# A change to a kernel

A Trainium2 kernel in Tile. Each change is traced through the code before it is run; then its result is given, and at the end why.

## The inputs

From the reference program:

~~~python
D_MODEL = 1024
BATCH = 1
SEQ = 512
DEPTH = 2
GRID_W = 64
CTX_LEN = 256
N_BRANCH = 4
BRANCH_W = 512
HY_CH = 512
HY_ORDER = 2
HY_BANDS = 16
HY_EMB = 1 + 2 * HY_BANDS
HY_FFN = 64
HY_MIN_DECAY = 3.07
HY_MAX_DECAY = 15.35
GA_HEADS = 4
GA_KV = 2
GA_HD = 128
ML_HEADS = 4
ML_HD = 128
ML_CHUNK = 64
ML_GATES = 2 * 2 * ML_HEADS
WA_HEADS = 8
WA_KV = 2
WA_HD = 64
WINDOW = 128
Q_BLOCK = 128
ROPE_BASE = 10000.0
D_FF = 4 * D_MODEL
EPS = 1e-6
NEG_INF = -1e30
HY_COLS = 3 * HY_CH
GA_COLS = (GA_HEADS + 2 * GA_KV) * GA_HD
ML_COLS = 4 * ML_HEADS * ML_HD + ML_GATES
WA_COLS = (WA_HEADS + 2 * WA_KV) * WA_HD
GATE_COLS = N_BRANCH * D_MODEL
N_IN = HY_COLS + GA_COLS + ML_COLS + WA_COLS + GATE_COLS
kernel_name = "hybrid_parallel_gated_diffusion_block"
_first_inputs = setup_inputs
_narrow_inputs = setup_inputs
~~~

The reference program's inputs, by name, type and shape:

~~~text
x: float32 [1, 512, 1024]
c: float32 [1, 1024]
ctx: float32 [1, 256, 1024]
c_ctx: float32 [1024]
w_mod: float32 [2, 1024, 6144]
b_mod: float32 [2, 6144]
ln1_g: float32 [2, 1024]
ln2_g: float32 [2, 1024]
w_in: float32 [2, 1024, 9488]
hy_conv_w: float32 [2, 3, 1536]
hy_conv_b: float32 [2, 1536]
hy_pe_w1: float32 [2, 33, 64]
hy_pe_b1: float32 [2, 64]
hy_freq: float32 [2, 2, 64]
hy_pe_w2: float32 [2, 64, 64]
hy_pe_b2: float32 [2, 64]
hy_pe_w3: float32 [2, 64, 2048]
hy_decay: float32 [2, 2048]
hy_skip: float32 [2, 2, 512]
ga_q_g: float32 [2, 128]
ga_k_g: float32 [2, 128]
ml_conv_w: float32 [2, 3, 1024]
ml_conv_b: float32 [2, 1024]
ml_gate_b: float32 [2, 16]
ml_norm_g: float32 [2, 512]
wa_sink: float32 [2, 8]
w_up: float32 [2, 4, 512, 1024]
w_out: float32 [2, 1024, 1024]
mlp_w1: float32 [2, 1024, 4096]
mlp_b1: float32 [2, 4096]
mlp_w2: float32 [2, 4096, 1024]
mlp_b2: float32 [2, 1024]
final_g: float32 [1024]
~~~

## The kernel

This version passes the check below. Parts that the changes do not touch are left out, as marked.

~~~python
import itertools
import math
from collections import deque
from contextlib import ExitStack
import numpy as np
import concourse.bass as bass
import concourse.tile as tile
from concourse import mybir
from concourse._compat import with_exitstack
F32 = mybir.dt.float32
F32R = mybir.dt.float32r
I32 = mybir.dt.int32
AF = mybir.ActivationFunctionType
ALU = mybir.AluOpType
AX = mybir.AxisListType
PSUM = bass.MemoryType.PSUM
DRAM = bass.MemoryType.DRAM
P = 128
D = 1024
KD = D // P
SEQ = 512
CTX = 256
TOT = SEQ + CTX
DEPTH = 2
EPS = 1e-6
NEG = -1e30
HY0, GA0, ML0, WA0, GT0 = 0, 1536, 2560, 4624, 5392
LAT = (0, SEQ)
CTXS = (SEQ, CTX)
NT, NS = 17, 8
LEAD = 7.0
MAGIC = 12582912.0
class Unit:
    def __init__(self, lab, body, pre=None, kind=None, end=False, after=0.0):
        self.lab, self.body, self.pre, self.kind, self.end, self.after = lab, body, pre, kind, end, after
        self.loaded = False
VROWS = [
# ... lines 38 to 41 left out
def host_constants():
# ... lines 43 to 52 left out
    pos = np.arange(SEQ)
# ... lines 54 to 64 left out
    for n in (SEQ, CTX):
        N = 2 * n
        bins = np.concatenate([np.arange(n // 2), n - 1 - np.arange(n // 2)])
        tt = np.arange(n // 2)
# ... lines 69 to 88 left out
def hybrid_block(ctx: ExitStack, tc: tile.TileContext, I, C, out, dbg=None, stop=None):
    nc = tc.nc
    dbg = dbg or {}
    cp = ctx.enter_context(tc.tile_pool(name="const", bufs=1))
    hp = ctx.enter_context(tc.tile_pool(name="hpool", bufs=1))
    rp = ctx.enter_context(tc.tile_pool(name="raw", bufs=4))
    wp = ctx.enter_context(tc.tile_pool(name="wsplit", bufs=6))
    sp = ctx.enter_context(tc.tile_pool(name="slots", bufs=1))
    tp = ctx.enter_context(tc.tile_pool(name="tiny", bufs=18))
    pp = ctx.enter_context(tc.tile_pool(name="psum", bufs=1, space=PSUM))
    dp = ctx.enter_context(tc.tile_pool(name="scratch", bufs=1, space=DRAM))
    cnt, ph, clk, last, busy = [0], ["pre"], [0.0], [None], [False]
    def uid(s):
        cnt[0] += 1
        return f"{ph[0]}__{s}_{cnt[0]}"
    def slot(dt=F32, name="s"):
        return sp.tile([P, TOT], dt, tag="t", name=uid(name), bufs=NT)
    def big(dt=F32, name="s"):
        return sp.tile([P, 1024], dt, tag="s", name=uid(name), bufs=NS)
    def tiny(w, name="t"):
        return tp.tile([P, w], F32, tag=f"t{w}", name=uid(name))
    def p2():
        return pp.tile([P, 1024], F32, tag="p2", name=uid("p2"), bufs=2)
    def p1():
        return pp.tile([P, 512], F32, tag="p1", name=uid("p1"), bufs=2)
    def pf1():
        return pp.tile([P, 512], F32, tag="m", name=uid("m"), bufs=2)
    def yslot():
        return sp.tile([P, TOT], F32R, tag="y", name=uid("y"), bufs=8)
    def fslot(name):
        return sp.tile([P, TOT], F32, tag="y", name=uid(name), bufs=8)
    def gslot():
        return sp.tile([P, TOT], F32, tag="g", name=uid("g"), bufs=4)
    def acc_tile(segs, filler=False):
        if filler:
            return [(t0, n, pf1()[:, :n]) for t0, n in segs]
        w, t = span(segs), p2()
        return [(w.start, w.stop - w.start, t[:, w])]
    def dram(shape, name):
        return dp.tile(shape, F32, tag=name, name=name)
    def dump(name, ap, dst=None):
        if name in dbg:
            nc.sync.dma_start(dbg[name] if dst is None else dst(dbg[name]), ap)
    def const(name, shape, src=None, dt=F32, eng=None):
        t = cp.tile(shape, dt, tag=name, name=name)
        if src is not None:
            (eng or nc.sync).dma_start(t, src)
        return t
    def ts(o, i, a, b, op0, op1=None, eng=None):
        if op1 is None:
            (eng or nc.vector).tensor_scalar(o, i, a, None, op0)
        else:
            (eng or nc.vector).tensor_scalar(o, i, a, b, op0, op1)
    def tt(o, a, b, op, eng=None):
        (eng or nc.vector).tensor_tensor(o, a, b, op)
    def stt(o, a, s, b, op0, op1):
        nc.vector.scalar_tensor_tensor(o, a, s, b, op0, op1)
    def act(o, i, f, bias=0.0, scale=1.0, accum=None):
        if accum is None:
            nc.scalar.activation(o, i, f, bias=bias, scale=scale)
        else:
            nc.scalar.activation(o, i, f, bias=bias, scale=scale, accum_out=accum)
    def low(H, L, src, heng=None, leng=None):
        if heng is nc.vector:
            nc.vector.tensor_copy(H, src)
        else:
            nc.scalar.copy(H, src)
        tt(L, src, H.bitcast(F32), ALU.subtract, eng=leng)
    def in_order(ins, cost):
        if last[0] is not None:
            tc.add_manual_dep(ins.ins, last[0].ins.name, mybir.DependencyInfo(
                mybir.DependencyClass.NoSync, mybir.DependencyReason.DATA), reason="order")
        last[0] = ins
        clk[0] += cost
    def mm(ps, a, b, start, stop_, pos=None):
        n = int(np.prod(ps.shape[1:]))
        if a.dtype == F32R:
            cost = n * (0.43e-3 if n >= 256 else 1.7e-3)
        else:
            cost = max(n * 1.7e-3, 0.214) if n > 2 else 0.47
        if pos is None:
            in_order(nc.tensor.matmul(ps, lhsT=a, rhs=b, start=start, stop=stop_), cost)
        else:
            in_order(nc.tensor.matmul(ps, lhsT=a, rhs=b, start=start, stop=stop_, tile_position=pos),
                     cost * ps.shape[0] / P)
    def mm3(ps, a, b, start, stop_):
        mm(ps, a[0], b[0], start, False)
        mm(ps, a[0], b[1], False, False)
        mm(ps, a[1], b[0], False, stop_)
    def tr(o, i):
        n = i.partition_size() if hasattr(i, "partition_size") else i.shape[0]
        in_order(nc.tensor.transpose(o, i, ident[:n, :n]), 0.109)
# ... lines 181 to 199 left out
    spec = {}
    for l, n in ((0, SEQ), (0, CTX), (1, SEQ)):
        spec[l, n] = dram([2, 4, n // P, 2, P, P], f"spec{l}_{n}")
# ... lines 203 to 207 left out
    def load_vectors(l):
        vt = cp.tile([P, 256], F32, tag=f"vec{l}", name=f"vec{l}")
        raw = [slot(name="vraw"), slot(name="vraw")]
        nc.vector.memset(raw[1][:, :P], 0.0)
        for nm, k in VROWS:
            b = vbase[nm]
            if nm.endswith("_gs"):
                src = I[nm[:-1]][l].rearrange("(h x f) -> h x f", h=2, x=2)
                for h in range(2):
                    for x in range(2):
                        d0 = h * 64 + (1 - x) * 32
                        nc.sync.dma_start(raw[b // P][b % P : b % P + 1, d0 : d0 + 32], src[h, x : x + 1, :])
                continue
            src = I[nm][l]
            if len(src.shape) == 2:
                src = src.rearrange("a (r c) -> (a r) c", c=P)
            else:
                src = src.rearrange("(r c) -> r c", c=P)
            o = 0
            while o < k:
                m = min(k - o, P - (b + o) % P)
                nc.sync.dma_start(raw[(b + o) // P][(b + o) % P : (b + o) % P + m, :P], src[o : o + m, :])
                o += m
        ps = p1()
        for j in range(2):
            tr(ps[:, j * P : (j + 1) * P], raw[j][:, :P])
        nc.vector.tensor_copy(vt, ps[:, :256])
        return vt
    def vcol(vt, nm, i=0):
        b = vbase[nm] + i
        return vt[:, b : b + 1]
    def rawtile():
        return rp.tile([P, 512], F32, tag="raw", name=uid("raw"))
    def whalf():
        return [wp.tile([P, 512], F32R, tag=f"w{x}", name=uid(f"w{x}")).rearrange("p (k n) -> p k n", k=4) for x in "HL"]
    def load(src):
        raw = rawtile().rearrange("p (k n) -> p k n", k=4)
        if callable(src):
            src(raw)
        else:
            nc.sync.dma_start(raw, src.rearrange("(k p) n -> p k n", p=P))
        H, L = whalf()
        low(H, L, raw, leng=nc.gpsimd)
        return H, L
    def wcols(src, x):
        return src[512 * x : 512 * x + 512]
    def proj(ps, halves, mov):
        last_ = len(halves) - 1
        for x, half in enumerate(halves):
            if half is None:
                continue
            H, L = half
# ... lines 260 to 266 left out
    def now(g):
        for lat in g:
            clk[0] += lat or 0.0
    def span(segs):
        a = min(s[0] for s in segs)
        b = max(s[0] + s[1] for s in segs)
        return slice(a, b)
    def rsqrt_cols(o, src, n, scale=1.0):
        a, y, t = tiny(8, "ra"), tiny(8, "ry"), tiny(8, "rt")
        A, Y, T = a[:, :n], y[:, :n], t[:, :n]
        ts(A, src, scale, EPS, ALU.mult, ALU.add)
        ts(Y.bitcast(I32), A.bitcast(I32), -0.5, float(0x5F3759DF), ALU.mult, ALU.add)
        ts(A, A, -0.5, None, ALU.mult)
        for i in range(3):
            tt(T, Y, Y, ALU.mult)
            tt(T, T, A, ALU.mult)
            stt(o if i == 2 else Y, T, 1.5, Y, ALU.add, ALU.mult)
    def bcast_cols(ps, cols, n):
        for j in range(n):
            mm(ps[:, j * P : (j + 1) * P], cols[:, j : j + 1].to_broadcast([P, P]), ident, True, True)
# ... lines 287 to 292 left out
    scp = const("scp", [P, KD, 32])
    nc.vector.memset(scp, 0.0)
    nc.vector.tensor_copy(scp[:, :, 0:2], pcc[:, 0:16].rearrange("p (v k) -> p k v", v=2))
    modT = [const(f"modT{l}", [P, 48, 2]) for l in range(DEPTH)]
    def mod_block(l, vt, j):
        S = {}
        def pre(b, x):
            def f():
                S[b, x] = rawtile().rearrange("p (k n) -> p k n", k=4)
                c0 = j * 512 + b * P
                nc.sync.dma_start(S[b, x], I["w_mod"][l][512 * x : 512 * x + 512, c0 : c0 + P].rearrange("(k p) n -> p k n", p=P))
            return f
        def body(b, x):
            if (b, x) == (0, 0):
                S["ps"] = pf1()
            ps, rv = S["ps"], S.pop((b, x))
            for g in range(4):
                mm(ps[32 * g : 32 * g + 32, b * P : (b + 1) * P], scp[:, 4 * x + g, :], rv[:, g, :],
                   x == 0, x == 1, pos=(0, 32 * g))
            if (b, x) == (3, 1):
                S["ev"] = gslot()
                nc.scalar.copy(S["ev"][:, :512], ps)
            yield 0.0
        def finish():
            pm = pf1()
            for b in range(4):
                mm(pm[:, b * 64 : (b + 1) * 64], S["ev"][:, b * P : (b + 1) * P], sel, True, True)
            bb = vbase["b_mod"] + 4 * j
            tt(modT[l][:, 4 * j : 4 * j + 4, :], pm[:, :256].rearrange("p (b n) -> p b n", b=4)[:, :, 0:2],
               vt[:, bb : bb + 4].unsqueeze(2).to_broadcast([P, 4, 2]), ALU.add)
            yield 0.0
        lab = f"mod{l}"
        us = [Unit(lab, body(b, x), pre(b, x), "r", end=(b, x) == (3, 1)) for b in range(4) for x in range(2)]
        return us, Unit(lab, finish(), end=True)
    def mod_scale(l, vt, which, gname):
        t = cp.tile([P, KD, 2], F32, tag=f"msc{l}{which}", name=f"msc{l}_{which}")
        g = vt[:, vbase[gname] : vbase[gname] + KD].unsqueeze(2).to_broadcast([P, KD, 2])
        stt(t, modT[l][:, which * 8 : which * 8 + 8, :], 1.0, g, ALU.add, ALU.mult)
        return t
    def rms_stat(xs, segs):
        w = span(segs)
        a = slot(name="ssq")
        for k in range(KD):
            if k == 0:
                act(a[:, w], xs[0][:, w], AF.Square)
# ... lines 338 to 343 left out
        ps = p1()
# ... lines 345 to 352 left out
    def norm_mod(xs, segs, sc, sh, hH, hL):
        pb = yield from rms_stat(xs, segs)
        w = span(segs)
        for k in range(KD):
            t, f = slot(name="nt"), slot(name="nf")
            tt(t[:, w], xs[k][:, w], pb[:, w], ALU.mult)
            for i, (t0, n) in enumerate(segs):
                v = 0 if t0 == 0 else 1
                q = slice(t0, t0 + n)
                act(hH[:, k, q], t[:, q], AF.Identity, bias=sh[:, k, v : v + 1], scale=sc[:, k, v : v + 1])
                ts(f[:, q], t[:, q], sc[:, k, v : v + 1], sh[:, k, v : v + 1], ALU.mult, ALU.add)
            tt(hL[:, k, w], f[:, w], hH[:, k, w].bitcast(F32), ALU.subtract)
        yield 4.0
    def conv3(u, ps, w0, w1, w2, b):
        cuts = []
        for t0, n, ap in ps:
            cuts += [(t0, n, ap)] if n <= 512 else [(t0, 512, ap[:, :512]), (t0 + 512, n - 512, ap[:, 512:])]
        for t0, n, ap in cuts:
            e = t0 + n
            act(u[:, t0:e], ap, AF.Identity, bias=b, scale=w1)
            stt(u[:, t0 + 1 : e], ap[:, : n - 1], w0, u[:, t0 + 1 : e], ALU.mult, ALU.add)
            stt(u[:, t0 : e - 1], ap[:, 1:], w2, u[:, t0 : e - 1], ALU.mult, ALU.add)
    rs_t = {}
    def sine(o, src, b, fr, n):
        a, r = fslot(name="sa"), fslot(name="sr")
        A, R = a[0:64, :n], r[0:64, :n]
        ts(A, src, b, fr, ALU.add, ALU.mult)
        ts(R, A, 1.0 / (2 * math.pi), MAGIC, ALU.mult, ALU.add)
        ts(R, R, MAGIC, None, ALU.subtract)
        c1 = 6.28125
        c2 = float(np.float32(2 * math.pi - c1))
        stt(A, R, -c1, A, ALU.mult, ALU.add)
        stt(A, R, -c2, A, ALU.mult, ALU.add)
        ts(A, A, 3.1415925, -3.1415925, ALU.min, ALU.max)
        act(o, A, AF.Sin)
    def filter_spectrum(l, n):
        kt, nb = n // P, n // 256
        zt, mw = fslot(name="zt"), fslot(name="mw")
        nc.sync.dma_start(zt[0:33, :n], C[f"zt{n}"])
        nc.sync.dma_start(mw[0:33, 0:64], I["hy_pe_w1"][l])
        nc.sync.dma_start(mw[0:64, 64:128], I["hy_pe_w2"][l])
        cols = tiny(8, "fcol")
        for j, src in enumerate((I["hy_pe_b1"][l], I["hy_pe_b2"][l], I["hy_freq"][l, 0], I["hy_freq"][l, 1])):
            nc.sync.dma_start(cols[0:64, j : j + 1], src.rearrange("(p o) -> p o", o=1))
        ps = pf1()
        mm(ps[0:64, :n], mw[0:33, 0:64], zt[0:33, :n], True, True)
        h1 = fslot(name="h1")
        sine(h1[0:64, :n], ps[0:64, :n], cols[0:64, 0:1], cols[0:64, 2:3], n)
        yield 6.0
        ps = pf1()
        mm(ps[0:64, :n], mw[0:64, 64:128], h1[0:64, :n], True, True)
        h2 = fslot(name="h2")
        sine(h2[0:64, :n], ps[0:64, :n], cols[0:64, 1:2], cols[0:64, 3:4], n)
        yield 6.0
        tabs = []
        for nm in ("fc", "fs"):
            t = big(name=nm)
            tv = t[:, : kt * n // 2].rearrange("p (k n) -> p k n", k=kt)
            nc.sync.dma_start(tv, C[f"{nm}{n}"].rearrange("(k p) n -> p k n", p=P))
            tabs.append(tv)
        rs = const(f"rs{l}_{n}", [P, 8])
        rs_t[l, n] = rs
        sd = spec[l, n]
        for o in range(2):
            for hf in range(2):
                dec, w3 = fslot(name="dec"), fslot(name="w3")
                for d in range(2):
                    c0 = (o * 2 + d) * 512 + hf * 256
# ... lines 421 to 426 left out
                for k in range(kt):
                    pf = pf1()
                    mm(pf, h2[0:64, k * P : (k + 1) * P], w3[0:64, :512], True, True)
                    env, f = fslot(name="env"), fslot(name="filt")
                    act(env[:, :512], dec[:, :512], AF.Exp, scale=ntn[n][:, k : k + 1])
                    tt(f[:, :512], pf, env[:, :512], ALU.mult)
# ... lines 433 to 435 left out
                    else:
                        act(env[:, :512], f[:, :512], AF.Square)
                        tt(acc[:, :512], acc[:, :512], env[:, :512], ALU.add, eng=nc.gpsimd)
                    ab = abs_[k // 2][:, (k % 2) * 512 : (k % 2) * 512 + 512]
                    tt(ab[:, 0:256], f[:, 0:256], f[:, 256:512], ALU.add, eng=nc.gpsimd)
                    tt(ab[:, 256:512], f[:, 0:256], f[:, 256:512], ALU.subtract, eng=nc.gpsimd)
                    yield 1.0
                yield 3.0
                tt(acc[:, 0:256], acc[:, 0:256], acc[:, 256:512], ALU.add)
                pc = pf1()
                for c in range(2):
                    mm(pc[:, c : c + 1], acc[:, c * P : (c + 1) * P], ones, True, True)
                r0 = o * 4 + hf * 2
                rsqrt_cols(rs[:, r0 : r0 + 2], pc[:, 0:2], 2)
                for ri in range(2):
                    for b in range(nb):
                        pe = pf1()
                        for par in range(2):
                            ks = range(par * kt // 2, (par + 1) * kt // 2)
                            for k in ks:
                                mm(pe[:, par * 256 : par * 256 + 256], tabs[ri][:, k, b * P : (b + 1) * P],
                                   abs_[k // 2][:, (k % 2) * 512 + ri * 256 : (k % 2) * 512 + ri * 256 + 256], k == ks[0], k == ks[-1])
                        od, kk = fslot(name="od"), fslot(name="kk")
                        nc.scalar.copy(od[:, :256], pe[:, 256:512])
                        tt(kk[:, 0:256], pe[:, 0:256], od[:, :256], ALU.add)
                        tt(kk[:, 256:512], pe[:, 0:256], od[:, :256], ALU.subtract)
                        for m in range(2):
                            nc.sync.dma_start(sd[o, hf * 2 : hf * 2 + 2, m * nb + b, ri, :, :].rearrange("c p n -> p c n"),
                                              kk[:, m * 256 : m * 256 + 256].rearrange("p (c n) -> p c n", c=2))
                        yield 0.5
    def hview(hH, hL):
        return lambda k: (hH[:, k, :], hL[:, k, :])
    def intake(l, specs, mov):
        def weights(col, segs, permute, use):
            w = I["w_in"][l][:, col : col + P]
            return [load((lambda raw, x=x: permute(raw, x)) if permute else wcols(w, x)) for x in range(2)]
        while busy[0]:
            yield 0.4
        busy[0] = True
        ahead = weights(*specs[0])
        yield LEAD
        for i, (col, segs, permute, use) in enumerate(specs):
            W = ahead
            if i + 1 < len(specs):
                ahead = weights(*specs[i + 1])
            ps = acc_tile(segs)
            yield from proj(ps, W, mov)
            use(ps)
        busy[0] = False
    def evac(dst, ps, f=None):
        for t0, n, ap in ps:
            (f or nc.scalar.copy)(dst[:, t0 : t0 + n], ap)
    def tokens_major(v, segs):
        dst = p2()
        for t0, n in segs:
            for j in range(t0 // P, (t0 + n) // P):
                tr(dst[:, j * P : (j + 1) * P], v[:, j * P : (j + 1) * P])
        return dst
    def window_branch(l, vt, mov, segs, ymk):
# ... lines 495 to 501 left out
        def rope(ps, sg):
# ... lines 503 to 512 left out
            H, L = slot(F32R, "wqH"), slot(F32R, "wqL")
# ... lines 514 to 517 left out
        K, Q, Y, PY = {}, {}, {}, {}
        def query(j):
            def perm(raw, x):
                for r in range(2):
                    c0 = WA0 + (j + 4 * r) * 64
                    nc.sync.dma_start(raw[:, :, r * 64 : r * 64 + 64],
                                      wcols(I["w_in"][l][:, c0 : c0 + 64], x).rearrange("(k p) n -> p k n", p=P))
            def use(ps):
                Q[j] = rope(ps, segs)
            return 0, segs, perm, use
        def use_k(ps):
            K[0] = rope(ps, full)
# ... lines 530 to 532 left out
        V = slot(name="wV")
# ... lines 534 to 536 left out
        def step(j, i, r):
# ... lines 538 to 583 left out
                    PT = slot(name="wpt")
# ... lines 585 to 607 left out
    def global_branch(l, vt, mov, segs, ymk):
# ... lines 609 to 619 left out
        def take(ps):
            s, sq = slot(name="gr"), slot(name="gsq")
            evac(s, ps)
            evac(sq, ps, lambda d, a: act(d, a, AF.Square))
            return s, sq
        def prep(s, sq, sg, nm, normed):
# ... lines 626 to 653 left out
            H, L = slot(F32R, "gqH"), slot(F32R, "gqL")
# ... lines 655 to 657 left out
        K, Q, Y = {}, {}, {}
        def key(kv):
            def use_k(ps):
                K[kv] = take(ps)
            def use_v(ps):
                V = slot(name="vT")
                evac(V, ps)
                K[kv] += (V,)
            return [(GA0 + 512 + kv * P, full, None, use_k), (GA0 + 768 + kv * P, full, None, use_v)]
        def query(h):
            def use(ps):
                Q[h] = take(ps)
            return GA0 + h * P, segs, None, use
        def rows(kv, h):
            yield from intake(l, (key(kv) if kv is not None else []) + [query(h)], mov)
            if kv is not None:
                s, sq, v = K[kv]
                pt = tokens_major(v, full)
                V = slot(name="gV")
                nc.vector.tensor_copy(V[:, :TOT], pt[:, :TOT])
                kH, kL, _ = yield from prep(s, sq, full, "ga_k_g", True)
                K[kv] = kH, kL, V
            else:
                yield 2.0
            Q[h] = yield from prep(*Q[h], segs, "ga_q_g", False)
        def step(h, i):
# ... lines 684 to 704 left out
            PT = big(name="gpt")
# ... lines 706 to 725 left out
    def mlstm_branch(l, vt, mov, segs, ymk):
# ... lines 727 to 730 left out
        raw = rawtile()
        nc.sync.dma_start(raw[:, :128].rearrange("p (k n) -> p k n", k=KD),
                          I["w_in"][l][:, ML0 + 2048 : ML0 + 2064].rearrange("(k p) n -> p k n", p=P))
        W = []
        for x in range(2):
            H, L = (t.rearrange("p k n -> p (k n)") for t in whalf())
# ... lines 737 to 748 left out
        G = slot(name="mG")
        evac(G, pg, lambda d, a: ts(d, a, gb[:, 0:1], None, ALU.add))
        ab, e = slot(name="mab"), slot(name="me")
# ... lines 752 to 762 left out
        B, A, M = slot(name="mB"), slot(name="mA"), slot(name="mM")
# ... lines 764 to 783 left out
        R = big(name="mR")
# ... lines 785 to 794 left out
        for x, (src, dst, js) in enumerate(((A, colA, range(6)), (E2, colE, range(6)), (Sx, colS, range(4, 6)))):
# ... lines 796 to 804 left out
        def silu_conv(ps, ci, sg):
            u, o = slot(name="mu"), slot(name="mq")
            conv3(u, ps, vcol(vt, "ml_conv_w", ci), vcol(vt, "ml_conv_w", 8 + ci),
                  vcol(vt, "ml_conv_w", 16 + ci), vcol(vt, "ml_conv_b", ci))
            q = span(sg)
            th = slot(name="mth")
            act(th[:, q], u[:, q], AF.Tanh, scale=0.5)
            stt(o[:, q], th[:, q], 1.0, u[:, q], ALU.add, ALU.mult)
            return o
# ... lines 814 to 816 left out
        S = {}
        def head(h):
            T = {}
            def use(nm, f):
                def g(ps):
                    T[nm] = f(ps)
                return g
            def take_v(ps):
                v = slot(name="vT")
                evac(v, ps)
                return v
# ... lines 828 to 833 left out
            V = big(name="mV")
# ... lines 835 to 838 left out
        def mix(h):
# ... lines 840 to 859 left out
            for d in range(2):
                cidx = 32 * d + h
                MB, MD = big(name="MB"), slot(name="MD")
# ... lines 863 to 962 left out
    def hyena_branch(l, vt, mov, segs, ymk):
# ... lines 964 to 981 left out
        U = {}
        def inputs(ct):
            U[ct] = [slot(name="hu") for _ in range(3)]
            def spec_(g):
                ci = g * 4 + ct
                return (HY0 + ci * P, segs, None,
                        lambda ps: conv3(U[ct][g], ps, vcol(vt, "hy_conv_w", ci), vcol(vt, "hy_conv_w", 12 + ci),
                                         vcol(vt, "hy_conv_w", 24 + ci), vcol(vt, "hy_conv_b", ci)))
            yield from intake(l, [spec_(g) for g in range(3)], mov)
        def conv(ct, o, t0, n):
# ... lines 992 to 1010 left out
            X = big(name="X")
# ... lines 1012 to 1042 left out
        def mix(ct):
            for o in range(2):
                yield from pipe([conv(ct, o, t0, n) for t0, n in segs])
                yield 5.0
            ymk(ct)(None, U[ct][0], nc.gpsimd)
# ... lines 1048 to 1051 left out
    def ymaker(l, n, segs):
        yd = dram([4, 2, P, TOT], f"yd{l}_{n}")
        w = span(segs)
        def mk(j):
            H, L = slot(F32R, "yH"), slot(F32R, "yL")
            def put(seg=None, src=None, leng=None):
                if src is not None:
                    q = w if seg is None else slice(seg[0], seg[0] + seg[1])
                    src = src[:, w] if seg is None else src[:, : seg[1]]
                    low(H[:, q], L[:, q], src, leng=leng)
                if seg is None:
                    for x, t in enumerate((H, L)):
                        nc.sync.dma_start(yd[j, x][:, w], t[:, w].bitcast(F32))
                    dump(f"y{'abcd'[n]}{l}", H[:, w].bitcast(F32), lambda d: d[j][:, w])
            return put
        return yd, mk
    def gate_units(l, n, m, mov, segs, put, after=0.0):
        W, T = {}, {}
        src = I["w_in"][l][:, GT0 + n * D + m * P : GT0 + n * D + (m + 1) * P]
        def pre(x):
            def f():
                W[x] = load(wcols(src, x))
            return f
        def body(x):
            if x == 0:
                T["ps"] = acc_tile(segs, True)
            yield from proj(T["ps"], [None] * x + [W.pop(x)] + [None] * (1 - x), mov)
            if x:
                put(T["ps"])
        return [Unit(f"gt{l}", body(x), pre(x), "w", end=x == 1, after=after) for x in range(2)]
    def pipe(gens, depth=2):
        it, live, more = iter(gens), [], True
        while True:
            while more and len(live) < depth:
# ... lines 1086 to 1088 left out
                else:
                    live.append([g, clk[0]])
            if not live:
                return
            e = next((e for e in live if e[1] <= clk[0] + 1e-6), None)
            if e is None:
                yield min(e[1] for e in live) - clk[0]
                continue
            try:
                e[1] = next(e[0]) + clk[0]
            except StopIteration:
                live.remove(e)
            yield 0.0
    jobs, side = deque(), deque()
    cur = [None, 0.0, False]
    def prefetch():
        n = {"w": 0, "r": 0}
        if cur[0] is not None and cur[0].kind:
            n[cur[0].kind] += 1
        for u in itertools.islice(jobs, 12):
            if u.pre is None:
                continue
            if not u.loaded:
                if n[u.kind] >= 2 or u.after > clk[0] + 1e-6:
                    return
                ph[0] = u.lab
                u.pre()
                u.loaded, u.after = True, clk[0] + LEAD
            n[u.kind] += 1
    def next_fill():
        if cur[0] is not None:
            return cur[1]
        t = jobs[0].after if jobs else 1e9
        if side and not cur[2]:
            t = min(t, side[0].after)
        return t
    def fill_step():
        mine, t = ph[0], clk[0] + 1e-6
        if cur[0] is None:
            if side and not cur[2] and side[0].after <= t:
                q = side
            else:
                prefetch()
                ph[0] = mine
                if not jobs or jobs[0].after > t:
                    return False
                q = jobs
            cur[0], cur[1] = q.popleft(), 0.0
            if q is jobs:
                cur[2] = not cur[0].end
                prefetch()
        if cur[1] > t:
            ph[0] = mine
            return False
        ph[0] = cur[0].lab
        try:
            cur[1] = next(cur[0].body) + clk[0]
        except StopIteration:
            cur[0] = None
        ph[0] = mine
        return True
    def run(lab, gen, pace=0):
        ready, i = clk[0], 0
        while True:
            if ready <= clk[0] + 1e-6:
                ph[0] = lab
                try:
                    ready = next(gen) + clk[0]
                except StopIteration:
                    return
                i += 1
                if pace and i % pace == 0:
                    fill_step()
            elif not fill_step():
                clk[0] = min(ready, max(next_fill(), clk[0] + 0.05))
    def drain(q=None):
        while cur[0] is not None or jobs or side:
            if not fill_step():
                clk[0] = max(next_fill(), clk[0] + 0.05)
    def side_steps(lab, g):
        def one(u):
            lat = next(g, None)
            if lat is not None:
                side.appendleft(Unit(lab, None, end=True, after=clk[0] + lat))
                side[0].body = one(side[0])
            yield 0.0
        u = Unit(lab, None, end=True)
        u.body = one(u)
        side.append(u)
    def up_weights(l, n, m):
        src = I["w_up"][l, n][:, m * P : (m + 1) * P]
        def perm(raw):
            for r in range(2):
                nc.sync.dma_start(raw[64 * r : 64 * r + 64],
                                  src[256 * r : 256 * r + 256, :].rearrange("(k p) n -> p k n", p=64))
        return load(perm if n == 3 else src)
    def y_load(yd, w, tile_):
        ys = []
        for j in range(4):
            t = [tile_() for _ in range(2)]
            for x in range(2):
                nc.sync.dma_start(t[x][:, w].bitcast(F32), yd[j, x][:, w])
            ys.append(t)
        return ys
    def merge_units(l, n, mov, segs, yd, gd=None, first=False):
        w = span(segs)
        T = {}
        after = clk[0] + 6.0
        def tanh_to(m):
            def put(ps):
                T["g", m] = gslot()
                evac(T["g", m], ps, lambda d, a: act(d, a, AF.Tanh, scale=0.5))
            return put
        def pre(m):
            def f():
                if m == 0:
                    T["y"] = y_load(yd, w, yslot)
                T["w", m] = up_weights(l, n, m)
                if gd is not None:
                    sg = gslot()
                    nc.sync.dma_start(sg[:, w], gd[m][:, w])
                    act(sg[:, w], sg[:, w], AF.Tanh, scale=0.5)
                    T["g", m] = sg
                if not first:
                    T["a", m] = gslot()
                    nc.sync.dma_start(T["a", m][:, w], accd[m][:, w])
            return f
        def body(m):
            pu = acc_tile(segs, True)
            yield from proj(pu, [T.pop(("w", m))], lambda k: T["y"][k])
            sg = T.pop(("g", m))
            for t0, c, ap in pu:
                stt(sg[:, t0 : t0 + c], sg[:, t0 : t0 + c], 1.0, ap, ALU.add, ALU.mult)
            if not first:
                ac = T.pop(("a", m))
                tt(ac[:, w], sg[:, w], ac[:, w], ALU.add, eng=nc.gpsimd)
                sg = ac
            nc.sync.dma_start(accd[m][:, w], sg[:, w])
        us = []
        for m in range(KD):
            if gd is None:
                us += gate_units(l, n, m, mov, segs, tanh_to(m), after)
            us.append(Unit(f"mg{n}x{l}", body(m), pre(m), "w", end=True, after=after))
        return us
    def last_merge(l, n, gd, segs, yd, out_):
        w = span(segs)
        ys = y_load(yd, w, lambda: slot(F32R, "y0"))
        for m in range(KD):
# ... lines 1237 to 1245 left out
            H, L = yslot(), big(F32R, "mL")
            low(H[:, w], L[:, w], ac[:, w])
            out_.append((H, L))
    def residual(x, ps, g, k):
        for t0, n, ap in ps:
            for a, b, v in ((0, SEQ, 0), (SEQ, TOT, 1)):
                a, b = max(a, t0), min(b, t0 + n)
                if a < b:
                    stt(x[:, a:b], ap[:, a - t0 : b - t0], g[:, k, v : v + 1], x[:, a:b], ALU.mult, ALU.add)
    def out_proj(l, mov, segs):
        xs = []
        w = span(segs)
        for k in range(KD):
            x = slot(name="x")
            nc.sync.dma_start(x[:, w], xd[k][:, w])
            W = [load(wcols(I["w_out"][l][:, k * P : (k + 1) * P], h)) for h in range(2)]
            ps = acc_tile(segs)
            now(proj(ps, W, lambda i: mov[i]))
            residual(x, ps, modT[l][:, 16:24, :], k)
            xs.append(x)
        return xs
    def mlp(l, vt, xs, mov, segs):
        w = span(segs)
        g2 = modT[l][:, 40:48, :]
        gb = const(f"g2b{l}", [P, 16])
        gbv = gb.rearrange("p (k v) -> p k v", v=2)
        tt(gbv, g2, vt[:, vbase["mlp_b2"] : vbase["mlp_b2"] + KD].unsqueeze(2).to_broadcast([P, KD, 2]), ALU.mult)
        for k in range(KD):
            for t0, n in segs:
                v = 0 if t0 == 0 else 1
                q = slice(t0, t0 + n)
                ts(xs[k][:, q], xs[k][:, q], gbv[:, k, v : v + 1], None, ALU.add, eng=None)
        def up(c):
            a = []
            for j in range(4):
                f = c * 4 + j
                ps = acc_tile(segs)
                W = [load(wcols(I["mlp_w1"][l][:, f * P : (f + 1) * P], h)) for h in range(2)]
                yield from proj(ps, W, mov)
                r, q = slot(name="mr"), slot(name="mq")
                evac(r, ps, lambda d, a: act(d, a, AF.Relu, bias=vcol(vt, "mlp_b1", f)))
                tt(q[:, w], r[:, w], r[:, w], ALU.mult, eng=nc.gpsimd)
                H, L = yslot(), big(F32R, "aL")
                low(H[:, w], L[:, w], q[:, w])
                a.append((H, L))
            return a
        def down(c, a):
            for m in range(KD):
                ps = acc_tile(segs)
                W = load(I["mlp_w2"][l][c * 512 : (c + 1) * 512, m * P : (m + 1) * P])
                yield from proj(ps, [W], lambda k: a[k])
                residual(xs[m], ps, g2, m)
        prev = None
        for c in range(8):
            a = yield from up(c)
            if prev is not None:
                yield from down(c - 1, prev)
            prev = a
        yield from down(7, prev)
    full = [LAT, CTXS]
    vts = {}
    vts[0] = load_vectors(0)
    xs = []
    toks = []
    for j in range(6):
        t = big(name="xin")
        src = I["x"][0][j * P : (j + 1) * P, :] if j < 4 else I["ctx"][0][(j - 4) * P : (j - 3) * P, :]
        nc.sync.dma_start(t, src)
        toks.append(t)
    for k in range(KD):
        ps = p2()
        for j in range(6):
            tr(ps[:, j * P : (j + 1) * P], toks[j][:, k * P : (k + 1) * P])
        x = slot(name="x")
        nc.scalar.copy(x[:, :TOT], ps[:, :TOT])
        xs.append(x)
    def spill(xs, w):
        for k in range(KD):
            nc.sync.dma_start(xd[k][:, w], xs[k][:, w])
    def first_mod(us):
        loads = [u for u in us if u.pre]
        for u in loads[:2]:
            u.pre()
        yield LEAD
        i = 2
        for u in us:
            yield from u.body
            if u.pre:
                if i < len(loads):
                    loads[i].pre()
                    i += 1
                yield 0.8
    def mod_units(l, js):
        blocks = [mod_block(l, vts[l], j) for j in js]
        us = list(blocks[0][0])
        for a, b in zip(blocks, blocks[1:] + [None]):
            if b is not None:
                us += b[0]
            us.append(a[1])
        return us
    side_steps("spec0", itertools.chain(filter_spectrum(0, SEQ), filter_spectrum(0, CTX)))
    run("mod0", first_mod(mod_units(0, range(4))))
    for l in range(DEPTH):
        segs = full if l < DEPTH - 1 else [LAT]
        w = span(segs)
        vt = vts[l]
        if l:
            side_steps(f"spec{l}", filter_spectrum(l, SEQ))
        sc1 = mod_scale(l, vt, 1, "ln1_g")
        hH = hp.tile([P, KD, TOT], F32R, tag="hH", name=uid("hH"))
        hL = hp.tile([P, KD, TOT], F32R, tag="hL", name=uid("hL"))
        run(f"norm{l}", norm_mod(xs, full, sc1, modT[l][:, 0:8, :], hH, hL))
        spill(xs, span(segs))
        mov = hview(hH, hL)
        for k in range(KD):
            if f"h{l}" in dbg:
                dump(f"h{l}", hH[:, k, :].bitcast(F32), lambda d, k=k: d[k])
        gd = {n: dram([KD, P, TOT], f"gate{l}_{n}") for n in (2, 0)}
        def store_to(n, m):
            def put(ps):
                sg = gslot()
                evac(sg, ps)
                nc.sync.dma_start(gd[n][m][:, w], sg[:, w])
            return put
        blocks, done = [mod_block(l, vt, j) for j in range(4, 12)], None
        for i, (n, m) in enumerate((n, m) for n in (2, 0) for m in range(KD)):
            jobs.extend(gate_units(l, n, m, mov, segs, store_to(n, m)))
            if done is not None:
                jobs.append(done)
                done = None
            if i % 2 == 0:
                jobs.extend(blocks[i // 2][0])
                done = blocks[i // 2][1]
        yds = {}
        for n, lab, branch in ((3, "wa", window_branch), (1, "ga", global_branch), (2, "ml", mlstm_branch),
                               (0, "hy", hyena_branch)):
            yds[n], mk = ymaker(l, n, segs)
            run(f"{lab}{l}", branch(l, vt, mov, segs, mk))
            if n:
                jobs.extend(merge_units(l, n, mov, segs, yds[n], gd.get(n), first=n == 3))
            while n == 1 and side:
                if not fill_step():
                    clk[0] = max(next_fill(), clk[0] + 0.05)
        drain()
        sc2 = mod_scale(l, vt, 4, "ln2_g")
        res = []
        run(f"mg0x{l}", last_merge(l, 0, gd[0], segs, yds[0], res))
        ts(modT[l][:, 16:24, :], modT[l][:, 16:24, :], 0.5, None, ALU.mult)
        ph[0] = f"out{l}"
        xs = out_proj(l, res, segs)
        for k in range(KD):
            dump(f"xm{l}", xs[k][:, w], lambda d, k=k: d[k][:, w])
        hH = hp.tile([P, KD, TOT], F32R, tag="hH", name=uid("hH"))
        hL = hp.tile([P, KD, TOT], F32R, tag="hL", name=uid("hL"))
        run(f"nrm2x{l}", norm_mod(xs, segs, sc2, modT[l][:, 24:32, :], hH, hL))
        if l + 1 < DEPTH:
            vts[l + 1] = load_vectors(l + 1)
            jobs.extend(mod_units(l + 1, range(4)))
        run(f"mlp{l}", mlp(l, vt, xs, hview(hH, hL), segs), pace=5)
        drain()
        for k in range(KD):
            dump(f"xo{l}", xs[k][:, w], lambda d, k=k: d[k][:, w])
    ph[0] = "fin"
    fg = slot(name="fg")
    nc.sync.dma_start(fg[0:8, :P], I["final_g"].rearrange("(k p) -> k p", p=P))
    pf = p1()
    tr(pf[:, 0:8], fg[0:8, :P])
    fgc = tiny(8, "fgc")
    nc.vector.tensor_copy(fgc, pf[:, 0:8])
    got = {}
    def stat():
        got["pb"] = yield from rms_stat(xs, [LAT])
# ... lines 1418 to 1422 left out
        ps = p2()
# ... lines 1424 to 1431 left out
_INS = ["x", "c", "ctx", "c_ctx", "w_mod", "b_mod", "ln1_g", "ln2_g", "w_in", "hy_conv_w", "hy_conv_b",
# ... lines 1433 to 1435 left out
def kernel(**inputs):
# ... lines 1437 to 1440 left out
    def add(dst, name, key, a):
        a = np.ascontiguousarray(a)
        arrays[key] = a
        dst[name] = nc.dram_tensor(key, a.shape, mybir.dt.from_np(a.dtype), kind="ExternalInput").ap()
# ... lines 1445 to 1448 left out
    out = nc.dram_tensor("out_0_dram", (1, SEQ, D), F32, kind="ExternalOutput").ap()
# ... lines 1450 to 1454 left out
~~~

## The check

Each version is built for the chip and then run in the instruction-level simulator with its race detector on. The run must end, and the outputs must be finite and agree with the reference within bounds. A version can fail by a data race, a semaphore race, a deadlock, NaN or inf, wrong values, a read of memory that it has not written, or a refusal by the build. The simulator fills memory that was never written with NaN and refuses most reads of bytes that still belong to an earlier tile. Tile gives a tile its slot at its first write; tiles of one tag take their slots in the order in which the code first writes them, while other ready work may be reordered; a deadlock over slots is found when the kernel is built.

## Change 1, to the kernel above

~~~diff
--- before.py
+++ after.py
@@ -303,15 +303,15 @@
                 nc.sync.dma_start(S[b, x], I["w_mod"][l][512 * x : 512 * x + 512, c0 : c0 + P].rearrange("(k p) n -> p k n", p=P))
             return f
         def body(b, x):
-            if (b, x) == (0, 0):
+            if x == 0:
                 S["ps"] = pf1()
+                if b == 0:
+                    S["ev"] = gslot()
             ps, rv = S["ps"], S.pop((b, x))
             for g in range(4):
-                mm(ps[32 * g : 32 * g + 32, b * P : (b + 1) * P], scp[:, 4 * x + g, :], rv[:, g, :],
-                   x == 0, x == 1, pos=(0, 32 * g))
-            if (b, x) == (3, 1):
-                S["ev"] = gslot()
-                nc.scalar.copy(S["ev"][:, :512], ps)
+                mm(ps[32 * g : 32 * g + 32, 0:P], scp[:, 4 * x + g, :], rv[:, g, :], x == 0, x == 1, pos=(0, 32 * g))
+            if x:
+                nc.scalar.copy(S["ev"][:, b * P : (b + 1) * P], ps[:, 0:P])
             yield 0.0
         def finish():
             pm = pf1()
@@ -322,7 +322,7 @@
                vt[:, bb : bb + 4].unsqueeze(2).to_broadcast([P, 4, 2]), ALU.add)
             yield 0.0
         lab = f"mod{l}"
-        us = [Unit(lab, body(b, x), pre(b, x), "r", end=(b, x) == (3, 1)) for b in range(4) for x in range(2)]
+        us = [Unit(lab, body(b, x), pre(b, x), "r", end=x == 1) for b in range(4) for x in range(2)]
         return us, Unit(lab, finish(), end=True)
     def mod_scale(l, vt, which, gname):
         t = cp.tile([P, KD, 2], F32, tag=f"msc{l}{which}", name=f"msc{l}_{which}")
@@ -385,25 +385,30 @@
         stt(A, R, -c2, A, ALU.mult, ALU.add)
         ts(A, A, 3.1415925, -3.1415925, ALU.min, ALU.max)
         act(o, A, AF.Sin)
+    def filter_hidden(l, ns):
+        for n in ns:
+            zt, mw = fslot(name="zt"), fslot(name="mw")
+            nc.sync.dma_start(zt[0:33, :n], C[f"zt{n}"])
+            nc.sync.dma_start(mw[0:33, 0:64], I["hy_pe_w1"][l])
+            nc.sync.dma_start(mw[0:64, 64:128], I["hy_pe_w2"][l])
+            cols = tiny(8, "fcol")
+            for j, src in enumerate((I["hy_pe_b1"][l], I["hy_pe_b2"][l], I["hy_freq"][l, 0], I["hy_freq"][l, 1])):
+                nc.sync.dma_start(cols[0:64, j : j + 1], src.rearrange("(p o) -> p o", o=1))
+            yield 5.0
+            ps = pf1()
+            mm(ps[0:64, :n], mw[0:33, 0:64], zt[0:33, :n], True, True)
+            h1 = fslot(name="h1")
+            sine(h1[0:64, :n], ps[0:64, :n], cols[0:64, 0:1], cols[0:64, 2:3], n)
+            yield 6.0
+            ps = pf1()
+            mm(ps[0:64, :n], mw[0:64, 64:128], h1[0:64, :n], True, True)
+            hidden[l, n] = fslot(name="h2")
+            sine(hidden[l, n][0:64, :n], ps[0:64, :n], cols[0:64, 1:2], cols[0:64, 3:4], n)
+        yield 6.0
+    hidden = {}
     def filter_spectrum(l, n):
         kt, nb = n // P, n // 256
-        zt, mw = fslot(name="zt"), fslot(name="mw")
-        nc.sync.dma_start(zt[0:33, :n], C[f"zt{n}"])
-        nc.sync.dma_start(mw[0:33, 0:64], I["hy_pe_w1"][l])
-        nc.sync.dma_start(mw[0:64, 64:128], I["hy_pe_w2"][l])
-        cols = tiny(8, "fcol")
-        for j, src in enumerate((I["hy_pe_b1"][l], I["hy_pe_b2"][l], I["hy_freq"][l, 0], I["hy_freq"][l, 1])):
-            nc.sync.dma_start(cols[0:64, j : j + 1], src.rearrange("(p o) -> p o", o=1))
-        ps = pf1()
-        mm(ps[0:64, :n], mw[0:33, 0:64], zt[0:33, :n], True, True)
-        h1 = fslot(name="h1")
-        sine(h1[0:64, :n], ps[0:64, :n], cols[0:64, 0:1], cols[0:64, 2:3], n)
-        yield 6.0
-        ps = pf1()
-        mm(ps[0:64, :n], mw[0:64, 64:128], h1[0:64, :n], True, True)
-        h2 = fslot(name="h2")
-        sine(h2[0:64, :n], ps[0:64, :n], cols[0:64, 1:2], cols[0:64, 3:4], n)
-        yield 6.0
+        h2 = hidden[l, n]
         tabs = []
         for nm in ("fc", "fs"):
             t = big(name=nm)
@@ -437,9 +442,9 @@
                         act(env[:, :512], f[:, :512], AF.Square)
                         tt(acc[:, :512], acc[:, :512], env[:, :512], ALU.add, eng=nc.gpsimd)
                     ab = abs_[k // 2][:, (k % 2) * 512 : (k % 2) * 512 + 512]
-                    tt(ab[:, 0:256], f[:, 0:256], f[:, 256:512], ALU.add, eng=nc.gpsimd)
-                    tt(ab[:, 256:512], f[:, 0:256], f[:, 256:512], ALU.subtract, eng=nc.gpsimd)
-                    yield 1.0
+                    tt(ab[:, 0:256], f[:, 0:256], f[:, 256:512], ALU.add)
+                    tt(ab[:, 256:512], f[:, 0:256], f[:, 256:512], ALU.subtract)
+                    yield 2.0
                 yield 3.0
                 tt(acc[:, 0:256], acc[:, 0:256], acc[:, 256:512], ALU.add)
                 pc = pf1()
@@ -462,7 +467,11 @@
                         for m in range(2):
                             nc.sync.dma_start(sd[o, hf * 2 : hf * 2 + 2, m * nb + b, ri, :, :].rearrange("c p n -> p c n"),
                                               kk[:, m * 256 : m * 256 + 256].rearrange("p (c n) -> p c n", c=2))
-                        yield 0.5
+                        yield 1.2
+    def filters(l, ns):
+        yield from filter_hidden(l, ns)
+        for n in ns:
+            yield from filter_spectrum(l, n)
     def hview(hH, hL):
         return lambda k: (hH[:, k, :], hL[:, k, :])
     def intake(l, specs, mov):
@@ -1099,44 +1108,40 @@
             except StopIteration:
                 live.remove(e)
             yield 0.0
-    jobs, side = deque(), deque()
-    cur = [None, 0.0, False]
+    jobs, side, mods = deque(), deque(), deque()
+    cur = [None, 0.0, None]
     def prefetch():
-        n = {"w": 0, "r": 0}
-        if cur[0] is not None and cur[0].kind:
-            n[cur[0].kind] += 1
-        for u in itertools.islice(jobs, 12):
-            if u.pre is None:
-                continue
-            if not u.loaded:
-                if n[u.kind] >= 2 or u.after > clk[0] + 1e-6:
-                    return
-                ph[0] = u.lab
-                u.pre()
-                u.loaded, u.after = True, clk[0] + LEAD
-            n[u.kind] += 1
+        for q, kind in ((jobs, "w"), (mods, "r")):
+            n = 1 if cur[0] is not None and cur[0].kind == kind else 0
+            for u in itertools.islice(q, 6):
+                if u.pre is None:
+                    continue
+                if n >= 2 or not u.loaded and u.after > clk[0] + 1e-6:
+                    break
+                if not u.loaded:
+                    ph[0] = u.lab
+                    u.pre()
+                    u.loaded, u.after = True, clk[0] + LEAD
+                n += 1
+    def queues():
+        if cur[2] is not None:
+            return [cur[2]] if cur[2] else []
+        return [q for q in (side, mods, jobs) if q]
     def next_fill():
         if cur[0] is not None:
             return cur[1]
-        t = jobs[0].after if jobs else 1e9
-        if side and not cur[2]:
-            t = min(t, side[0].after)
-        return t
+        return min([q[0].after for q in queues()] + [1e9])
     def fill_step():
         mine, t = ph[0], clk[0] + 1e-6
         if cur[0] is None:
-            if side and not cur[2] and side[0].after <= t:
-                q = side
-            else:
-                prefetch()
-                ph[0] = mine
-                if not jobs or jobs[0].after > t:
-                    return False
-                q = jobs
+            prefetch()
+            ph[0] = mine
+            q = next((q for q in queues() if q[0].after <= t and (q[0].loaded or not q[0].pre)), None)
+            if q is None:
+                return False
             cur[0], cur[1] = q.popleft(), 0.0
-            if q is jobs:
-                cur[2] = not cur[0].end
-                prefetch()
+            cur[2] = None if cur[0].end else q
+            prefetch()
         if cur[1] > t:
             ph[0] = mine
             return False
@@ -1161,8 +1166,8 @@
                     fill_step()
             elif not fill_step():
                 clk[0] = min(ready, max(next_fill(), clk[0] + 0.05))
-    def drain(q=None):
-        while cur[0] is not None or jobs or side:
+    def drain():
+        while cur[0] is not None or jobs or side or mods:
             if not fill_step():
                 clk[0] = max(next_fill(), clk[0] + 0.05)
     def side_steps(lab, g):
@@ -1304,7 +1309,6 @@
         yield from down(7, prev)
     full = [LAT, CTXS]
     vts = {}
-    vts[0] = load_vectors(0)
     xs = []
     toks = []
     for j in range(6):
@@ -1312,6 +1316,7 @@
         src = I["x"][0][j * P : (j + 1) * P, :] if j < 4 else I["ctx"][0][(j - 4) * P : (j - 3) * P, :]
         nc.sync.dma_start(t, src)
         toks.append(t)
+    vts[0] = load_vectors(0)
     for k in range(KD):
         ps = p2()
         for j in range(6):
@@ -1343,19 +1348,21 @@
                 us += b[0]
             us.append(a[1])
         return us
-    side_steps("spec0", itertools.chain(filter_spectrum(0, SEQ), filter_spectrum(0, CTX)))
+    side_steps("spec0", filters(0, (SEQ, CTX)))
     run("mod0", first_mod(mod_units(0, range(4))))
     for l in range(DEPTH):
         segs = full if l < DEPTH - 1 else [LAT]
         w = span(segs)
         vt = vts[l]
         if l:
-            side_steps(f"spec{l}", filter_spectrum(l, SEQ))
+            side_steps(f"spec{l}", filters(l, (SEQ,)))
         sc1 = mod_scale(l, vt, 1, "ln1_g")
         hH = hp.tile([P, KD, TOT], F32R, tag="hH", name=uid("hH"))
         hL = hp.tile([P, KD, TOT], F32R, tag="hL", name=uid("hL"))
         run(f"norm{l}", norm_mod(xs, full, sc1, modT[l][:, 0:8, :], hH, hL))
         spill(xs, span(segs))
+        if l + 1 < DEPTH:
+            vts[l + 1] = load_vectors(l + 1)
         mov = hview(hH, hL)
         for k in range(KD):
             if f"h{l}" in dbg:
@@ -1367,15 +1374,10 @@
                 evac(sg, ps)
                 nc.sync.dma_start(gd[n][m][:, w], sg[:, w])
             return put
-        blocks, done = [mod_block(l, vt, j) for j in range(4, 12)], None
-        for i, (n, m) in enumerate((n, m) for n in (2, 0) for m in range(KD)):
-            jobs.extend(gate_units(l, n, m, mov, segs, store_to(n, m)))
-            if done is not None:
-                jobs.append(done)
-                done = None
-            if i % 2 == 0:
-                jobs.extend(blocks[i // 2][0])
-                done = blocks[i // 2][1]
+        mods.extend(mod_units(l, range(4, 12)))
+        for n in (2, 0):
+            for m in range(KD):
+                jobs.extend(gate_units(l, n, m, mov, segs, store_to(n, m)))
         yds = {}
         for n, lab, branch in ((3, "wa", window_branch), (1, "ga", global_branch), (2, "ml", mlstm_branch),
                                (0, "hy", hyena_branch)):
@@ -1399,8 +1401,7 @@
         hL = hp.tile([P, KD, TOT], F32R, tag="hL", name=uid("hL"))
         run(f"nrm2x{l}", norm_mod(xs, segs, sc2, modT[l][:, 24:32, :], hH, hL))
         if l + 1 < DEPTH:
-            vts[l + 1] = load_vectors(l + 1)
-            jobs.extend(mod_units(l + 1, range(4)))
+            mods.extend(mod_units(l + 1, range(4)))
         run(f"mlp{l}", mlp(l, vt, xs, hview(hH, hL), segs), pace=5)
         drain()
         for k in range(KD):
~~~

### Trace

1. The diff in order.
 - `mod_block.body`: a `pf1()` tile (tag "m", 2 banks) per `b`; `ev` (tag "g", 4 slots) taken at `b == 0`; columns `0:P`; a copy per `b`; `end=x == 1`.
 - `filter_hidden` split out; `hidden[l, n]` are `fslot` tiles (tag "y", 8 slots).
 - `filter_spectrum`: two ops move from gpsimd to vector; longer yields; `filters` chains the parts.
 - Scheduler: third queue `mods`; `cur[2]` holds a queue; `prefetch`, `queues`, `next_fill`, `fill_step`, `drain` rewritten.
 - `load_vectors(0)` after the token loads; `load_vectors(1)` after norm 0.
 - Mod units leave `jobs` for `mods`.

2. Mod matmuls. First trip b=0, x=0: four matmuls to partitions 0-31, 32-63, 64-95, 96-127, columns 0:128, start true. Then x=1, start false, stop true, same columns. Does one group's start clear another's bits? The Trainium skill's PSUM page puts clearing at bank × quadrant, and each `g` owns its quadrant, so no group is cut. The contraction for x=1 uses `scp[:, 4 + g, :]` with `rv[:, g, :]`. As before, the quadrants hold partial sums over k which `finish` adds with `sel`. Middle trip b=2: new tile, copy to `ev[:, 256:384]`. Last, b=3: `384:512`. `finish` reads `S["ev"][:, b*P:(b+1)*P]`, all four written. Values hold.

3. Can another filler group enter between x=0 and x=1? x=0 has `end` false, so `cur[2] = mods`, and `queues()` returns only `[mods]` while it is nonempty. x=1 is loaded by `prefetch` since `n` starts at 0 once `cur[0]` is None. In `first_mod`, side steps do run between them. They take "m" tiles one at a time (`ps`, `pf`, `pc`, `pe`), each drained before the next, while the mod tile holds one bank of two. A bank always turns over.

4. Tag "g". `mod_units` emits block a, block b, finish a, so two `ev` tiles live together, now longer. Against them: `store_to` one at a time; n=3 merges one `T["g"]`; n=1 merges `T["a", m]` and `T["g", m]`, making 4 of 4. For n=1 the next `T["a"]` is taken only once gate x=0 of m+1 has ended, after merge m was emitted. It waits for that merge alone.

5. For n=2, two merges in flight take 2 × 2 = 4 slots. A new `ev` written then would wait for merge m, whose `acc_tile(segs, True)` wants both "m" banks, one held by the mod tile awaiting its copy: a cycle. Does `mods` still hold work there? `mods` has 32 pairs. Before merge 2 come 16 gate pairs, then 8 gate pairs plus 8 merges twice: 48 job groups. `queues()` puts `mods` before `jobs`, and a full-width pair costs about 8 on the clock against LEAD 7. The mods should run out well before this point.

6. Tag "raw", 4 slots. At most two mod raws are outstanding: with cur of kind "r", n starts at 1. Weight raws are freed by their `low` ops without waiting for PE. Two slots turn over.

7. Who writes `hidden` before it is read? `filters` exhausts `filter_hidden` first. For (SEQ, CTX) it writes `hidden[0,512][0:64, :512]` and `hidden[0,256][0:64, :256]`; `filter_spectrum` reads `h2[0:64, k*P:(k+1)*P]` with k < n/128, in range. `hidden = {}` is bound before any generator runs.

8. Tag "y" inside the spectrum: 2 hidden, dec, w3, acc, env, filt. From the printed lines that is 7 of 8; `od` and `kk` come after env and filt are spent. The `abs_` views reach column 1024, wider than an `fslot`. Lines of `filter_spectrum` are left out here, so acc's own allocation is not visible. In the second SEQ sine: h1, sa, sr, h2, then zt and mw for CTX, still under 8. It fits.

9. Tag "y" against `y_load`, which takes all eight slots in `pre(0)` of merge 3. If it is emitted while the side generator is unfinished, the next `w3` or `env` waits for merges whose matmuls follow it in `in_order`: deadlock. Formerly 64 mod units and 8 finishes stood ahead of merge 3 in `jobs`; now only 32 gate units do. How far is the side by then?
 - Layer 0 has about 5 hidden yields and 36 + 20 spectrum yields. Nominal latency is 28 + 63 + 38, about 129. The hidden part and some spectrum steps fall in `mod0` (7 + 32 × 1.02, about 40) and norm, with no jobs competing.
 - The gates cost 32 × 3.96, about 127 of PE, and must fit around window and global intake, each projection 7.9. Merge units are appended only after the window branch returns, `after = clk + 6`.
 - `side` is first in `queues()`. Between pairs, prefetch holds only one next unit while one is current, leaving a gap of about 3 when the main branch is idle: two or three side steps per pair. Under a busy main branch it can be one.

10. Layer 1: 39 side yields, latency about 80. Gates cost 2.64 each, but LEAD 7 spaces them, widening the gap to about 4. The window branch must also end before merges exist. Nothing in the code forbids an early `y_load`; only this timing does, and `proj`, `step` and `prep` yields are left out. The `while n == 1 and side` loop still finishes the spectrum before hyena.

11. Scheduler liveness. With `cur[2]` set and its head unloaded, `prefetch` loads it and sets `after`; `next_fill` returns that or 1e9, and `run` takes the minimum with `ready`. In `drain`, can 1e9 arise with work left? `queues()` is empty only if all are empty, or if `cur[2]` is an empty queue. Each x=0 is followed by its x=1, so the latter does not occur. `drain` also tests `mods`.

12. Engine legality. The moved adds and subtracts read SBUF and write SBUF on vector: legal. The ev copy reads fp32 PSUM on scalar: legal. `pf` goes to vector as before.

13. `load_vectors`. `vts[0]` is set before `mod_units(0, ...)`. `vts[1]`, tag `vec1`, is filled once in layer 0 and used by `mod_units(1, ...)` and layer 1. Its two "t" slots follow the spill, with x tiles 8 of 17. Rows and memset are unchanged.

14. `modT` readers. Blocks 4 to 11 finish by the `drain()` before `mod_scale(l, vt, 4, ...)`; layer 1 blocks 0 to 3 by the drain after mlp. Both now include `mods`.

15. Weighing. Values, PSUM groups and liveness of the queues close. The riskiest new access is `y_load`'s claim on the "y" slots, next to the unfinished spectrum. `queues()` with `side` first is the line that favours it, though it does not prove it. The likeliest result is a pass; the failure to fear is a slot deadlock at build.

Verdict before the run: it passes the check (chance of passing: 62 in 100).

### Result

The version deadlocked.

~~~text
DeadlockException: Deadlock detected!
Tile mg3x0__y_916_4819 (needed by I-4821, InstDMACopy from kernel.py::1195) is waiting for a slot of tag 'y' of pool 'slots' (bufs=8); all of that tag's slots are held by mg3x0__y_909_4806, mg3x0__y_910_4807, mg3x0__y_911_4810, mg3x0__y_912_4811, mg3x0__y_913_4814, mg3x0__y_914_4815, mg3x0__y_915_4818, spec0__h2_76_406.
Tile mg3x0__raw_1010_5284 (needed by I-5285, InstDMACopy from kernel.py::1187) is waiting for a slot of tag 'raw' of pool 'raw' (bufs=4); all of that tag's slots are held by mod0__raw_942_4942, mod0__raw_943_4949, mod0__raw_997_5210, mod0__raw_998_5217.
If the tiles on a line above must be live at the same time, raise bufs= for their tag or give some of them another tag.
  line 1451, in kernel: with tile.TileContext(nc) as tc:
~~~

## Trying a fix

Step 9 found it: `y_load` for `mg3x0` got seven of eight "y" slots (909 to 915); tile 916 waits on `spec0__h2_76_406`, whose remaining readers sit behind the merge. The four `mod0` raws are likely stuck behind it. Merge 3 must be queued only after `side` empties.

~~~diff
--- before.py
+++ after.py
@@ -1384,9 +1384,9 @@
             yds[n], mk = ymaker(l, n, segs)
             run(f"{lab}{l}", branch(l, vt, mov, segs, mk))
+            while n == 3 and side:
+                if not fill_step():
+                    clk[0] = max(next_fill(), clk[0] + 0.05)
             if n:
                 jobs.extend(merge_units(l, n, mov, segs, yds[n], gd.get(n), first=n == 3))
-            while n == 1 and side:
-                if not fill_step():
-                    clk[0] = max(next_fill(), clk[0] + 0.05)
         drain()
         sc2 = mod_scale(l, vt, 4, "ln2_g")
~~~

In both layers the loop emits the whole spectrum before any merge unit exists, so no `y_load` can precede a use of `h2`. Between fill steps `side` is empty only when its generator has ended. No slot is added; gates and mods keep advancing in the loop. The remaining risk is the "g" tag: mods left at merge 2 could close the cycle of step 5, though 48 job groups against 32 mod pairs make that unlikely. Chance of passing: 85 in 100.

The patched version passed the check.

That the remaining readers of `h2` "sit behind the merge" is loose. The message lists no `w3` tile, so those matmuls still need a fresh `w3`. Its first write comes after tile 916 in tag "y", and tile 916 waits for `h2`. The order of slots alone closes this cycle. The pass confirms that finishing the spectrum before merge 3 is queued removes the deadlock; it does not prove the reading of the four raws, and the patched version was not run on a chip. The patch cures the fault. It gives up running spectrum steps beside global intake and merge 3. "must be queued only after" is too strong: `prefetch` could instead hold back `pre(0)` until the spectrum generator has ended.

## Why change 1 failed

A load that takes every slot of a tag must not be emitted while another user of that tag has work left that needs a fresh slot, if that user holds a tile which only this work releases, or if this work's matmuls come before the load's readers in the matmul order. The rule follows from Tile's slot order and from `in_order` on the matmuls. The earlier kernel had no guard for merge 3 either: 64 mod units and 8 finishes stood ahead of it in `jobs`, which likely let the spectrum end first.

On a chip. The build stops while the instructions are being ordered, so no program exists and nothing reaches a chip.

The trace in hindsight. Step 10 wrote "Nothing in the code forbids an early `y_load`", yet step 15 let "`queues()` with `side` first" weigh for a pass. That order only chooses among entries whose `after` has come, and `prefetch` runs `u.pre()` for a merge without looking at `side`. The loop `while n == 1 and side` came after the merge units for n=3 and n=1 were queued, so it could not protect merge 3. A cycle held off only by a clock estimate, after 72 units had left the queue ahead, called for a lower forecast.

Step 6 says "At most two mod raws are outstanding". That counts units loaded and not yet emitted, not slots held: a mod raw is released by its matmuls on PE, and the message shows four held. The same step says that weight raws are freed "without waiting for PE". Their `low` writes `H` and `L` from `whalf`, whose six slots per tag are freed by matmuls, so a stopped PE in the end holds weight raws as well. The cycle over tags "g" and "m" in step 5 is not what the message reports.

To carry over. When work is moved between queues of a software scheduler and a prefetched load takes every slot of a tag, look for a line that makes the other user of that tag finish before the load is emitted. A queue length or a simulated clock is not such a line.
